# A change to a kernel

A Trainium2 kernel in raw Bass. Each change is traced through the code before it is run; then its result is given, and at the end why.

## The inputs

From the reference program:

~~~python
D_MODEL = 1024
BATCH = 1
SEQ = 2048
DEPTH = 1
DEC_BATCH = 8
DEC_SEQ = 8
PAST_LEN = 16384
PAGE_SIZE = 128
MIX_WIDTH = D_MODEL
POOL_WIDTH = MIX_WIDTH // 2
SSM_WIDTH = MIX_WIDTH - POOL_WIDTH
POOL_WINDOWS = (2, 4, 8, 16)
N_POOL_GROUPS = len(POOL_WINDOWS)
POOL_GROUP = POOL_WIDTH // N_POOL_GROUPS
POOL_BUF = max(POOL_WINDOWS) - 1
SSM_GROUP = 16
N_SSM_GROUPS = SSM_WIDTH // SSM_GROUP
SSM_STATE = 64
DT_MIN = 1e-3
DT_MAX = 1e-1
N_EXPERT_GROUPS = 4
EXPERTS_PER_GROUP = 4
N_EXPERTS = N_EXPERT_GROUPS * EXPERTS_PER_GROUP
EXPERT_TOP_K = 2
EXPERT_HIDDEN = 256
N_MOD = 6
EPS = 1e-6
kernel_name = 'hybrid_pool_s5_hmoe_adaln_step'
~~~

The reference program's inputs, by name, type and shape:

~~~text
x_prompt: float32 [1, 2048, 1024]
x_sample: float32 [8, 8, 1024]
c_prompt: float32 [1, 1024]
c_sample: float32 [8, 1024]
state_pool: float32 [1, 8, 15, 512]
state_ssm_re: float32 [1, 8, 32, 64]
state_ssm_im: float32 [1, 8, 32, 64]
w_ada: float32 [1, 1024, 6144]
b_ada: float32 [1, 6144]
norm1_g: float32 [1, 1024]
w_in: float32 [1, 1024, 1024]
pool_w: float32 [1, 4, 128, 128]
pool_scale: float32 [1, 512]
ssm_a_re: float32 [1, 32, 64]
ssm_a_im: float32 [1, 32, 64]
ssm_log_dt: float32 [1, 32]
ssm_b_re: float32 [1, 32, 64, 16]
ssm_b_im: float32 [1, 32, 64, 16]
ssm_c_re: float32 [1, 32, 16, 64]
ssm_c_im: float32 [1, 32, 16, 64]
ssm_d: float32 [1, 32, 16]
glu_w: float32 [1, 512, 512]
glu_b: float32 [1, 512]
w_out: float32 [1, 1024, 1024]
norm2_g: float32 [1, 1024]
router_w1: float32 [1, 1024, 4]
router_b1: float32 [1, 4]
router_w2: float32 [1, 4, 1024, 4]
router_b2: float32 [1, 4, 4]
exp_w_gate: float32 [1, 16, 1024, 256]
exp_w_up: float32 [1, 16, 1024, 256]
exp_w_down: float32 [1, 16, 256, 1024]
final_norm_g: float32 [1024]
~~~

## The kernel

This version passes the check below. Parts that the changes do not touch are left out, as marked.

~~~python
from contextlib import ExitStack
import numpy as np
import concourse.bass as bass
from concourse import mybir
F32 = mybir.dt.float32
F32R = mybir.dt.float32r
I32 = mybir.dt.int32
ALU = mybir.AluOpType
ACT = mybir.ActivationFunctionType
AX_X = mybir.AxisListType.X
P = 128
D = 1024
KD = D // P
HALF = D // 2
QH = HALF // P
TP = 2048
NSEQ = 8
LSEQ = 8
TS = NSEQ * LSEQ
TOK = TP + TS
ROWS = NSEQ + 1
BLK = 512
NBLK = TP // BLK
TPB = BLK // P
# ... lines 25 to 30 stand in the diff
PAIRS = G // 2
BUF = 15
WINDOWS = (2, 4, 8, 16)
NE = 16
EPG = 4
FH = 256
NT = (TOK + P - 1) // P
EPS = 1e-6
MAXT = (2 * TOK + NE * (P - 1)) // P // 2 * 2
class Chain:
    def __init__(self, eng, sem):
        self.eng, self.sem, self.base, self.n = eng, sem, 0, 0
    def link(self, ins):
        self.n += 1
        ins.then_inc(self.sem, 1)
        self.eng.wait_ge(self.sem, self.base + self.n)
class Core:
    def __init__(self, nc, stack):
        self.nc, self.stack, self.stage = nc, stack, "all"
        self.own = []
    def sb(self, stack, name, shape, dt=F32):
        return stack.enter_context(self.nc.sbuf_tensor(f"{self.stage}_{name}", shape, dt))
    def ps(self, stack, name, shape):
        return stack.enter_context(self.nc.psum_tensor(f"{self.stage}_{name}", shape, F32))
    def sem(self, name):
        self.own.append(self.nc.alloc_semaphore(name=name))
        return self.own[-1]
    def clear_semaphores(self):
        self.nc.clear_and_free_semaphores(self.own)
        self.nc.all_engine_barrier()
        self.own = []
    def dram(self, name, shape, dt=F32):
        return self.nc.dram_tensor(name, shape, dt).ap()
def matmul3(pe, out, l_hi, l_lo, r_hi, r_lo, start, stop):
    pe.matmul(out, l_hi, r_hi, start=start, stop=False)
    pe.matmul(out, l_lo, r_hi, start=False, stop=False)
    return pe.matmul(out, l_hi, r_lo, start=False, stop=stop)
def adaln_first(k, a, s1, w_hi, w_lo, xraw, A1, B1):
    nc = k.nc
    k.stage = "adaln_first"
    with ExitStack() as st:
        c_sb = k.sb(st, "c_sb", [ROWS, D])
        cs = k.sb(st, "cs", [ROWS, D])
        brow = k.sb(st, "brow1", [ROWS, 2 * D])
        modA = k.sb(st, "modA", [ROWS, 2 * D])
        n1col = k.sb(st, "n1col", [P, KD])
        raw = k.sb(st, "raw1", [P, 2, KD, BLK])
        psT = k.ps(st, "psT1", [P, KD * ROWS])
        psB = k.ps(st, "psB1", [P, 2, BLK])
        psC = k.ps(st, "psC1", [P, 2 * KD * ROWS])
        c_in, small_in, silu_done, ct_ps, ada_mm, ada_row, modt_ps, modt_sb, w1_hi, w1_lo, ident_ok = [
            k.sem(n) for n in ("c_in", "small_in1", "silu_done", "ct_ps", "ada_mm", "ada_row", "modt_ps",
                               "modt_sb", "w1_hi", "w1_lo", "ident_ok")]
        raw_in = [k.sem(f"raw1_in{i}") for i in range(2)]
        NA = 2 * D // BLK
        with nc.Block() as block:
            @block.sync
            def _(sp):
                sp.dma_start(c_sb[0:1, :], a["c_prompt"]).then_inc(c_in, 16)
                sp.dma_start(c_sb[1:ROWS, :], a["c_sample"]).then_inc(c_in, 16)
                sp.dma_start(brow[:], a["b_ada"][:, 0:2 * D].broadcast_to([ROWS, 2 * D])).then_inc(small_in, 16)
                sp.dma_start(n1col[:], a["norm1_g"][0].rearrange("(k p) -> p k", p=P),
                             allow_slow_non_contiguous=True).then_inc(small_in, 16)
                ada = a["w_ada"][0].rearrange("(k p) n -> p k n", p=P)
                w_in = a["w_in"][0].rearrange("(k p) n -> p k n", p=P)
                for j in range(NA + 2):
                    if 2 <= j < NA + 2:
                        sp.wait_ge(ada_mm, j - 1)
                    src = ada[:, :, j * BLK:(j + 1) * BLK] if j < NA else w_in[:, :, (j - NA) * BLK:(j - NA + 1) * BLK]
                    sp.dma_start(raw[:, j % 2], src).then_inc(raw_in[j % 2], 16)
# ... lines 101 to 103 left out
            def _(pool):
# ... lines 105 to 109 left out
            def _(act):
# ... lines 111 to 116 left out
            def _(pe):
# ... lines 118 to 138 left out
            def _(dve):
# ... lines 140 to 148 left out
                dve.scalar_tensor_tensor(out=A1[:], in0=psC[:, KD * ROWS:].rearrange("p (k r) -> p k r", r=ROWS),
                                         scalar=1.0, in1=n1col[:].unsqueeze(2).broadcast_to([P, KD, ROWS]),
# ... lines 151 to 155 left out
def in_projection(k, a, s1, w_hi, w_lo, xraw, A1, B1, u_pool, u_ssm):
    nc = k.nc
    k.stage = "in_projection"
    with ExitStack() as st:
# ... lines 160 to 177 left out
        with nc.Block() as block:
            @block.sync
            def _(sp):
                for u in range(2):
                    sp.sem_inc(ust_out[u], 16)
                def stores(b, w):
                    for m in range(KD):
                        sp.wait_ge(u_evac, UE0 + 8 * b + m + 1)
                        sp.sem_inc(s1["store_go"], 1)
                        if m < QH:
                            dst = u_pool[m * P:(m + 1) * P, bass.ds(b * BLK, w)]
                            sp.dma_start(dst, ust[:, m % 2, 0:w]).then_inc(ust_out[m % 2], 16)
                        else:
                            c0 = NSEQ + b * (BLK // STEP) if w == BLK else 0
                            dst = u_ssm[(m - QH) * P:(m - QH + 1) * P, :, bass.ds(c0, w // STEP)]
                            sp.dma_start(dst, ust[:, m % 2, 0:w].rearrange("p (s c) -> p s c", s=STEP)
# ... lines 194 to 207 left out
            def _(act):
# ... lines 209 to 249 left out
            def _(dve):
# ... lines 251 to 283 left out
                for t in range(KD):
# ... lines 285 to 287 left out
                    dve.tensor_tensor(h, ps, A1[:, t, 1:ROWS].unsqueeze(2).broadcast_to([P, NSEQ, LSEQ]),
                                      ALU.mult).then_inc(s1["hs"], 1)
                    dve.wait_ge(s1["hs"], t + 1)
                    dve.tensor_tensor(h, h, B1[:, t, 1:ROWS].unsqueeze(2).broadcast_to([P, NSEQ, LSEQ]),
# ... lines 292 to 294 left out
            def _(pe):
# ... lines 296 to 318 left out
                    for m in range(KD):
                        product(b, m, BLK, b & 1)
                        for t in t_steps(m):
                            turn(b + 1, t, P, TPB)
                for m in range(KD):
                    product(NBLK - 1, m, BLK, (NBLK - 1) % 2)
                    for t in t_steps(m):
                        turn(NBLK, t, TS, 1)
                for m in range(KD):
                    product(NBLK, m, TS, NBLK % 2)
TWO_PI = 6.283185307179586
TWO_PI_HI = 6.28125
TWO_PI_MID = float(np.float32(TWO_PI - TWO_PI_HI))
TWO_PI_LO = TWO_PI - TWO_PI_HI - TWO_PI_MID
LN2 = 0.6931471805599453
LN2_HI = 0.693359375
LN2_LO = LN2 - LN2_HI
EXP_C = [1 / 5040, 1 / 720, 1 / 120, 1 / 24, 1 / 6, 1 / 2, 1.0]
ROUND = 12582912.0
ADA_W = 128
ADA_FIRST = 2 * D
ADA_N = (6 * D - ADA_FIRST) // ADA_W
ZP = BUF + TP
ZS = BUF + LSEQ
def mixers(k, a, o, mod_d, u_pool, u_ssm, mix_d, g_d):
    nc = k.nc
    k.stage = "mixers"
    with ExitStack() as st:
        U = k.sb(st, "U", [P, G, NCH])
        H = k.sb(st, "H", [P, 2, PAIRS, NCH + 1])
        scratch = k.sb(st, "scratch", [P, 2, 2, PAIRS * P])
        T = k.sb(st, "T", [P, G, P])
        VB = k.sb(st, "VB", [P, 2, PAIRS, P])
        CL = k.sb(st, "CL", [P, 2, PAIRS, (STEP + 1) * GH])
        raw = k.sb(st, "raw3", [P, 2, KD, ADA_W])
        brow = k.sb(st, "brow3", [1, 2, ADA_W])
        ones = k.sb(st, "ones3", [1, ROWS])
        modrow = k.sb(st, "modrow", [ROWS, 2, ADA_W])
        z = k.sb(st, "z", [P, 3, ZP])
        zs = k.sb(st, "zs", [P, QH, NSEQ, ZS])
        ws = k.sb(st, "ws", [P, 2, NSEQ, ZS])
        pooled_s = k.sb(st, "pooled_s", [P, TS])
        yst = k.sb(st, "yst", [P, 2, NCH])
        pst = k.sb(st, "pst", [P, 2, BLK])
        pw = k.sb(st, "pw", [P, QH, P])
        pscale = k.sb(st, "pscale", [P, QH])
        cnt_i = k.sb(st, "cnt_i", [P, 16], I32)
        cnt = k.sb(st, "cnt", [P, QH + 1, 16])
        B = k.sb(st, "B", [P, 2, PAIRS, GH])
        Bb = k.sb(st, "Bb", [P, 2, PAIRS, GH])
        C = k.sb(st, "C", [P, 2, PAIRS, GH])
        h0 = k.sb(st, "h0", [P, 2, NSEQ, PAIRS])
# ... lines 371 to 376 stand in the diff
        crow = Hf[0:GH, 0:2 * G * NS].rearrange("h (a n) -> h a n", a=2)
        o1 = 2 * G * NS
        arow = Hf[0:PAIRS, o1:o1 + 3 * P].rearrange("k (a n) -> k a n", a=3)
        dtrow = Hf[0:PAIRS, o1 + 3 * P:o1 + 3 * P + 4]
        o2 = o1 + 3 * P + 4
        h0row = Hf[:, o2:o2 + 2 * P].rearrange("p (a n) -> p a n", a=2)
        o3 = o2 + 2 * P
        sprow = Hf[0:NSEQ * BUF, o3:o3 + HALF]
        o4 = o3 + HALF
        nprow = Hf[0:TS, o4:o4 + 2 * HALF].rearrange("p (a n) -> p a n", a=2)
        o5 = o4 + 2 * HALF
        ztail = Hf[:, o5:o5 + QH * BUF].rearrange("p (q j) -> p q j", q=QH)
        o6 = o5 + QH * BUF
        zsrow = Hf[:, o6:o6 + QH * TS].rearrange("p (q j) -> p q j", q=QH)
        WB = scratch[:, 0].rearrange("p a (k n) -> p a k n", k=PAIRS)
        tmp = scratch[:, 1]
        KK = scratch[0:GH, 1].rearrange("h a n -> h (a n)").rearrange("h (g n) -> h g n", g=G)
        E = scratch[:].rearrange("p a b n -> p (a b n)").rearrange("p (a k c) -> p a k c", a=2, k=PAIRS)
        rt = VB[:].rearrange("p a k n -> p (a k n)").rearrange("p (t k c) -> p t k c", t=8, k=2)
        finrow = rt[:, 6].rearrange("p k (a n) -> p (k a) n", n=P)
        psA = k.ps(st, "psA3", [P, 2, BLK])
        psX = k.ps(st, "psX3", [P, 4, BLK])
        psP = k.ps(st, "psP3", [P, 2, BLK])
        names = ("tab_in", "c3_in", "h0_in", "sp_in", "pw_in", "u3_in", "zs_in", "z_in", "dt_row",
                 "x_fill", "x_evac", "ada2_mm", "a_evac", "arg", "sins", "wb_ready", "cl_ready",
                 "kk_diag", "t_zero", "t_in", "dve3", "pool3", "cnt_i_ok", "cnt_ok", "pooled", "p_mm", "p_evac",
                 "h_ready", "h_fix", "np_out", "fin_out", "b3_in", "d3_in", "ones_ok", "z_head", "zt_in")
        s = {n: k.sem(n) for n in names}
        raw_in = [k.sem(f"raw3_in{i}") for i in range(2)]
        mod_out = [k.sem(f"mod_out{i}") for i in range(2)]
        y_out = [k.sem(f"y_out{i}") for i in range(2)]
        p_out = [k.sem(f"p_out{i}") for i in range(2)]
        order = ["hist", "C", "h0", "np_s", "np_p", "tab"] + [f"VB{i}" for i in range(8)] + \
            [f"KK{i}" for i in range(8)] + [f"V{i}" for i in range(2 * PAIRS)] + [f"Y{i}" for i in range(G)] + \
            ["fin_p", "fin_s"]
        at = {n: i for i, n in enumerate(order)}
        PB = [(j * BLK, BLK) for j in range(NBLK)] + [(TP, TS)]
        with nc.Block() as block:
            @block.sync
            def _(sp):
                for i, n in enumerate(("ssm_a_re", "ssm_a_im")):
                    sp.dma_start(arow[:, i, :], a[n][0].rearrange("(k g) p -> k (g p)", g=2)).then_inc(s["tab_in"], 16)
                sp.dma_start(dtrow[:, 0:2], a["ssm_log_dt"][0].rearrange("(k g) -> k g", g=2)).then_inc(s["tab_in"], 16)
                for i, n in enumerate(("ssm_c_re", "ssm_c_im")):
                    sp.dma_start(crow[:, i, :].rearrange("h (g p) -> h g p", g=G),
                                 a[n][0].rearrange("g h p -> h g p")).then_inc(s["c3_in"], 16)
                for i, n in enumerate(("ssm_b_re", "ssm_b_im")):
                    sp.dma_start(B[:, i], a[n][0].rearrange("(k g) p h -> (g p) k h", g=2)).then_inc(s["b3_in"], 16)
                sp.dma_start(sprow, a["state_pool"][0].rearrange("b j c -> (b j) c")).then_inc(s["sp_in"], 16)
                for i, n in enumerate(("state_ssm_re", "state_ssm_im")):
                    sp.dma_start(h0row[:, i, :], a[n][0].rearrange("b (k g) p -> (b k) (g p)", g=2)
                                 ).then_inc(s["h0_in"], 16)
# ... lines 429 to 439 left out
                ada = a["w_ada"][0].rearrange("(k p) n -> p k n", p=P)
                def ada_load(j, u):
                    c0 = sp.snap((j + u) * ADA_W + ADA_FIRST) if not isinstance(j, int) else (j + u) * ADA_W + ADA_FIRST
                    sp.wait_ge(s["ada2_mm"], j + u + 1)
                    sp.dma_start(raw[:, u], ada[:, :, bass.ds(c0, ADA_W)]).then_inc(raw_in[u], 16)
# ... lines 445 to 447 left out
                for i in range(STEP):
                    sp.dma_start(U[i * GH:(i + 1) * GH, :, :],
                                 u_ssm[:, STEP - 1 - i, :].rearrange("(g h) c -> h g c", h=GH)).then_inc(s["u3_in"], 16)
# ... lines 451 to 454 left out
            def _(pool):
# ... lines 456 to 461 left out
                pool.wait_ge(s["x_evac"], at["hist"] + 1)
                for q, w in enumerate(WINDOWS):
# ... lines 464 to 470 left out
                    while lag < w:
# ... lines 472 to 490 left out
            def _(pe):
# ... lines 492 to 494 left out
                def slot(n):
                    i = at[n]
                    if i >= 4:
                        pe.wait_ge(s["x_evac"], i - 3)
                    return psX[:, i % 4, :]
                def ada(j0, j1):
                    with pe.Fori(j0, j1 - 1, 2) as j:
                        for u in range(2):
                            pe.wait_ge(raw_in[u], 16 * j + 32)
                            pe.wait_ge(s["a_evac"], j + u + 1)
                            out = psA[0:ROWS, u, 0:ADA_W]
                            for t in range(KD):
                                pe.matmul(out, k.cT[:, t, :], raw[:, u, t, :], start=t == 0, stop=False)
                            pe.matmul(out, ones[0:1, :], brow[0:1, u, :], start=False, stop=True
                                      ).then_inc(s["ada2_mm"], 1)
                def pooled_product(q):
                    pe.wait_ge(s["pw_in"], 32)
                    pe.wait_ge(s["pooled"], 2 * q + 2)
                    src = z[:, 1 + q % 2]
                    for j, (c0, w) in enumerate(PB):
                        n = 5 * q + j
                        if n >= 2:
                            pe.wait_ge(s["p_evac"], n - 1)
                        rhs = src[:, BUF + c0:BUF + c0 + w] if w == BLK else pooled_s[:]
                        pe.matmul(psP[:, n % 2, 0:w], pw[:, q, :], rhs, start=True, stop=True).then_inc(s["p_mm"], 1)
                pe.wait_ge(s["sp_in"], 16)
                x = slot("hist")
                nh = NSEQ * BUF
                for q in range(QH):
                    mm = pe.transpose(x[:, q * nh:(q + 1) * nh], sprow[:, q * P:(q + 1) * P], idt[0:nh, 0:nh])
                mm.then_inc(s["x_fill"], 1)
                pe.wait_ge(s["c3_in"], 32)
                x = slot("C")
                for i in range(2):
                    for p in range(PAIRS):
                        c0 = (i * PAIRS + p) * GH
                        mm = pe.transpose(x[:, c0:c0 + GH], crow[:, i, p * P:(p + 1) * P], idt[0:GH, 0:GH])
                mm.then_inc(s["x_fill"], 1)
                pe.wait_ge(s["h0_in"], 32)
                x = slot("h0")
                for i in range(2):
                    mm = pe.transpose(x[:, i * P:(i + 1) * P], h0row[:, i, :], idt[:])
                mm.then_inc(s["x_fill"], 1)
                pe.wait_ge(s["zt_in"], 32)
                x = slot("np_s")
                for q in range(QH):
                    mm = pe.transpose(x[0:TS, q * P:(q + 1) * P], zsrow[:, q, :], idt[:])
                mm.then_inc(s["x_fill"], 1)
                x = slot("np_p")
                for q in range(QH):
                    mm = pe.transpose(x[0:BUF, q * P:(q + 1) * P], ztail[:, q, :], idt[:])
                mm.then_inc(s["x_fill"], 1)
                pe.wait_ge(s["dt_row"], 1)
                x = slot("tab")
                for i in range(3):
# ... lines 550 to 556 stand in the diff
                    x = slot(f"VB{f}")
                    for j in range(4):
                        i, p = divmod(4 * f + j, PAIRS)
                        mm = pe.transpose(x[:, j * P:(j + 1) * P], WB[:, i, p, :], idt[:])
                    mm.then_inc(s["x_fill"], 1)
                pe.wait_ge(s["cl_ready"], 1)
                for f in range(8):
                    x = slot(f"KK{f}")
                    for j in range(4):
                        p, g2 = 4 * (f // 2) + j, f % 2
                        r = slice(NS * g2, NS * g2 + NS)
                        for i in range(2):
                            mm = pe.matmul(x[0:GH, j * P:(j + 1) * P], Bb[r, i, p, :], CL[r, i, p, 0:P],
                                           start=i == 0, stop=i == 1)
                    mm.then_inc(s["x_fill"], 1)
                pooled_product(1)
                pe.wait_ge(s["u3_in"], 16 * STEP)
                for p in range(PAIRS):
                    for i in range(2):
                        x = slot(f"V{2 * p + i}")
                        for g2 in range(2):
# ... lines 578 to 583 stand in the diff
                pe.wait_ge(s["t_in"], 16 * STEP)
                for g in range(G):
                    p, g2 = divmod(g, 2)
                    pe.wait_ge(s["h_ready"], g // 4 + 1)
                    x = slot(f"Y{g}")[:, 0:NCH]
                    r = slice(NS * g2, NS * g2 + NS)
                    pe.matmul(x, T[:, g, :], U[:, g, :], start=True, stop=False)
                    for i in range(2):
                        mm = pe.matmul(x, CL[r, i, p, GH:], H[r, i, p, 0:NCH], start=False, stop=i == 1)
                    mm.then_inc(s["x_fill"], 1)
                x = slot("fin_p")
                for i in range(2):
                    mm = pe.transpose(x[0:PAIRS, i * P:(i + 1) * P], H[:, i, :, NCH], idt[:])
                mm.then_inc(s["x_fill"], 1)
                x = slot("fin_s")
                for i in range(2):
                    mm = pe.transpose(x[:, i * P:(i + 1) * P], fin_s[:, i].rearrange("p b k -> p (b k)"), idt[:])
                mm.then_inc(s["x_fill"], 1)
            @block.scalar
            def _(act):
                act.sem_inc(s["a_evac"], 2)
                for u in range(2):
                    act.sem_inc(mod_out[u], 16)
                def evac(n, out, rows=P, w=BLK, func=None, f=None):
                    i = at[n]
                    act.wait_ge(s["x_fill"], i + 1)
                    x = psX[0:rows, i % 4, 0:w]
                    if f:
                        x = f(x)
                    (act.activation(out, x, func) if func else act.copy(out, x)).then_inc(s["x_evac"], 1)
                def ada(j0, j1):
                    with act.Fori(j0, j1 - 1, 2) as j:
                        for u in range(2):
                            c0 = act.snap((j + u) * ADA_W + ADA_FIRST)
                            act.wait_ge(mod_out[u], 8 * j + 16)
                            act.wait_ge(s["ada2_mm"], j + u + 3)
                            act.copy(modrow[:, u, :], psA[0:ROWS, u, 0:ADA_W]).then_inc(s["a_evac"], 1)
                            act.wait_ge(s["a_evac"], j + u + 3)
                            act.dma_start(mod_d[:, bass.ds(c0, ADA_W)], modrow[:, u, :]).then_inc(mod_out[u], 16)
                def pooled_out(q):
                    for j, (c0, w) in enumerate(PB):
                        n = 5 * q + j
                        act.wait_ge(s["p_mm"], n + 1)
                        if n >= 2:
                            act.wait_ge(p_out[n % 2], 16 * (n // 2))
                        act.activation(pst[:, n % 2, 0:w], psP[:, n % 2, 0:w], ACT.Copy,
                                       scale=pscale[:, q:q + 1]).then_inc(s["p_evac"], 1)
                        act.wait_ge(s["p_evac"], n + 1)
                        act.dma_start(mix_d[q * P:(q + 1) * P, c0:c0 + w], pst[:, n % 2, 0:w]).then_inc(p_out[n % 2], 16)
                evac("hist", zs[:, :, :, 0:BUF],
                     w=QH * NSEQ * BUF, f=lambda x: x.rearrange("p (q b j) -> p q b j", q=QH, b=NSEQ))
                evac("C", C[:].rearrange("p a k h -> p (a k h)"))
                evac("h0", h0[:].rearrange("p a b k -> p (a b k)"), w=2 * P)
                evac("np_s", nprow[:, 0, :], rows=TS)
                evac("np_p", nprow[0:BUF, 1, :], rows=BUF)
                evac("tab", sm[:, 0:3, :].rearrange("p a k -> p (a k)"), w=3 * PAIRS)
# ... lines 640 to 650 stand in the diff
                    evac(f"VB{f}", VB[:, i, p:p + 4, :].rearrange("p k n -> p (k n)"))
                for f in range(8):
                    evac(f"KK{f}", KK[:, 8 * (f // 2) + f % 2:8 * (f // 2) + 8:2, :], rows=GH,
                         f=lambda x: x.rearrange("h (g n) -> h g n", n=P))
                act.wait_ge(s["kk_diag"], 1)
                act.wait_ge(s["t_zero"], 1)
                for i in range(STEP):
                    t = STEP - 1 - i
                    act.dma_start(T[i * GH:(i + 1) * GH, :, t * GH:P], KK[:, :, 0:P - t * GH]).then_inc(s["t_in"], 16)
                pooled_out(1)
                act.wait_ge(s["np_out"], 48)
# ... lines 662 to 667 stand in the diff
                for g in range(G):
                    if g >= 2:
                        act.wait_ge(y_out[g % 2], 16 * (g // 2))
                    evac(f"Y{g}", yst[:, g % 2, :], w=NCH, func=ACT.Gelu_apprx_tanh)
                    act.wait_ge(s["x_evac"], at[f"Y{g}"] + 1)
                    act.dma_start(g_d[g * GH:(g + 1) * GH, :, :].rearrange("h t c -> t h c"),
                                  yst[:, g % 2, :]).then_inc(y_out[g % 2], 16)
                evac("fin_p", finrow[0:PAIRS, 0:2, :].rearrange("p a n -> p (a n)"), rows=PAIRS, w=2 * P)
                evac("fin_s", finrow[:, 2:4, :].rearrange("p a n -> p (a n)"), w=2 * P)
                act.wait_ge(s["x_evac"], at["fin_s"] + 1)
                for i, n in enumerate(("re", "im")):
                    act.dma_start(o[n + "_p"][0, 0].rearrange("(k g) p -> k (g p)", g=2), finrow[0:PAIRS, i, :]
                                  ).then_inc(s["fin_out"], 16)
                    act.dma_start(o[n + "_s"][0].rearrange("b (k g) p -> (b k) (g p)", g=2), finrow[:, 2 + i, :]
                                  ).then_inc(s["fin_out"], 16)
                act.wait_ge(s["fin_out"], 64)
                for u in range(2):
                    act.wait_ge(y_out[u], 16 * (G // 2))
                    act.wait_ge(p_out[u], 16 * 10)
                    act.wait_ge(mod_out[u], 16 * (1 + ADA_N // 2))
            @block.vector
            def _(dve):
                ch = Chain(dve, s["dve3"])
                tt, ts, stt = dve.tensor_tensor, dve.tensor_scalar, dve.scalar_tensor_tensor
                def exp(out, x, t, ti):
                    ch.link(ts(t[0], x, 1.0 / LN2, ROUND, ALU.mult, ALU.add))
                    ch.link(ts(t[0], t[0], ROUND, None, ALU.subtract))
                    ch.link(stt(out=t[1], in0=t[0], scalar=-LN2_HI, in1=x, op0=ALU.mult, op1=ALU.add))
                    ch.link(stt(out=t[1], in0=t[0], scalar=-LN2_LO, in1=t[1], op0=ALU.mult, op1=ALU.add))
                    ch.link(ts(ti, t[0], 127.0, 1.0, ALU.add, ALU.max))
                    ch.link(ts(ti, ti, 23, None, ALU.logical_shift_left))
                    ch.link(ts(t[2], t[1], EXP_C[0], None, ALU.mult))
                    for c in EXP_C[1:]:
                        ch.link(stt(out=t[2], in0=t[2], scalar=c, in1=t[1], op0=ALU.add, op1=ALU.mult))
                    ch.link(stt(out=out, in0=t[2], scalar=1.0, in1=ti.bitcast(F32), op0=ALU.add, op1=ALU.mult))
                dve.wait_ge(s["tab_in"], 48)
                exp(dtrow[:, 2:4], dtrow[:, 0:2], [sm[0:PAIRS, j, 0:2] for j in (20, 21, 22)],
                    sm[0:PAIRS, 23, 0:2].bitcast(I32))
                dve.tensor_copy(arow[:, 2, :].rearrange("k (g p) -> k g p", g=2),
                                dtrow[:, 2:4].unsqueeze(2).broadcast_to([PAIRS, 2, NS])).then_inc(s["dt_row"], 1)
                dve.wait_ge(s["cnt_i_ok"], 1)
                ch.link(dve.tensor_copy(cnt[:, QH, :], cnt_i[:]))
                for q, w in enumerate(WINDOWS):
                    ins = ts(cnt[:, q, :], cnt[:, QH, :], float(w), None, ALU.min)
                ch.link(ins)
                dve.reciprocal(cnt[:, 0:QH, :], cnt[:, 0:QH, :]).then_inc(s["cnt_ok"], 1)
                dve.wait_ge(s["x_evac"], at["tab"] + 1)
                S = [sm[:, i, :] for i in range(24)]
                tt(S[3], S[0], S[2], ALU.mult)
                ch.link(tt(S[4], S[1], S[2], ALU.mult))
                ch.link(ts(S[11], S[4], 1.0 / TWO_PI, ROUND, ALU.mult, ALU.add))
# ... lines 719 to 735 left out
                def cmul(outr, outi, ar, ai, br, bi, t, neg_i=False):
                    tt(t[0], ar, br, ALU.mult)
                    tt(t[1], ai, bi, ALU.mult)
                    tt(t[2], ar, bi, ALU.mult)
                    ch.link(tt(t[3], ai, br, ALU.mult))
                    tt(outr, t[0], t[1], ALU.subtract)
                    if neg_i:
                        ch.link(stt(out=outi, in0=t[2], scalar=-1.0, in1=t[3], op0=ALU.mult, op1=ALU.subtract))
                    else:
                        ch.link(tt(outi, t[2], t[3], ALU.add))
                m = 1
                while m < STEP:
                    bc = [PW[:, i, m:m + 1, :].broadcast_to([P, m, PAIRS]) for i in range(2)]
                    t4 = [tmp[:, 0, j * STEP * PAIRS:j * STEP * PAIRS + m * PAIRS].rearrange("p (m k) -> p m k", m=m)
                          for j in range(4)]
                    cmul(PW[:, 0, m + 1:2 * m + 1, :], PW[:, 1, m + 1:2 * m + 1, :], PW[:, 0, 1:m + 1, :],
                         PW[:, 1, 1:m + 1, :], bc[0], bc[1], t4)
                    m *= 2
                ch.link(ts(S[12], R(1), 1.0, None, ALU.subtract))
                tt(S[13], S[0], S[0], ALU.mult)
                ch.link(tt(S[14], S[1], S[1], ALU.mult))
                ch.link(tt(S[13], S[13], S[14], ALU.add))
                ch.link(dve.reciprocal(S[13], S[13]))
                tt(S[14], S[12], S[0], ALU.mult)
                tt(S[15], I(1), S[1], ALU.mult)
                tt(S[16], I(1), S[0], ALU.mult)
                ch.link(tt(S[17], S[12], S[1], ALU.mult))
                tt(S[14], S[14], S[15], ALU.add)
                ch.link(tt(S[16], S[16], S[17], ALU.subtract))
                tt(S[14], S[14], S[13], ALU.mult)
                ch.link(tt(S[15], S[16], S[13], ALU.mult))
                dve.wait_ge(s["b3_in"], 32)
                kb = [S[14 + i].unsqueeze(2).broadcast_to([P, PAIRS, GH]) for i in range(2)]
                NB = PAIRS * GH
                t4 = [tmp[:, 0, j * NB:(j + 1) * NB].rearrange("p (k h) -> p k h", k=PAIRS) for j in range(4)]
                cmul(Bb[:, 0], Bb[:, 1], B[:, 0], B[:, 1], kb[0], kb[1], t4)
                for hp in range(2):
                    ks = slice(8 * hp, 8 * hp + 8)
                    n = 8 * P
                    t4 = [tmp.rearrange("p a n -> p (a n)")[:, j * n:(j + 1) * n].rearrange("p (k t h) -> p k t h", k=8, h=GH)
                          for j in range(4)]
                    pb = [PW[:, i, 0:STEP, ks].rearrange("p t k -> p k t").unsqueeze(3).broadcast_to([P, 8, STEP, GH])
                          for i in range(2)]
                    bb = [Bb[:, i, ks].unsqueeze(2).broadcast_to([P, 8, STEP, GH]) for i in range(2)]
                    wo = [WB[:, i, ks].rearrange("p k (t h) -> p k t h", h=GH) for i in range(2)]
                    cmul(wo[0], wo[1], pb[0], pb[1], bb[0], bb[1], t4)
                dve.sem_inc(s["wb_ready"], 1)
                dve.wait_ge(s["x_evac"], at["C"] + 1)
                for hp in range(4):
                    ks = slice(4 * hp, 4 * hp + 4)
                    n = 4 * (STEP + 1) * GH
                    t4 = [tmp.rearrange("p a n -> p (a n)")[:, j * n:(j + 1) * n].rearrange("p (k t h) -> p k t h", k=4, h=GH)
                          for j in range(4)]
                    pb = [PW[:, i, :, ks].rearrange("p t k -> p k t").unsqueeze(3).broadcast_to([P, 4, STEP + 1, GH])
                          for i in range(2)]
                    cb = [C[:, i, ks].unsqueeze(2).broadcast_to([P, 4, STEP + 1, GH]) for i in range(2)]
                    co = [CL[:, i, ks].rearrange("p k (t h) -> p k t h", h=GH) for i in range(2)]
                    cmul(co[0], co[1], pb[0], pb[1], cb[0], cb[1], t4, neg_i=True)
                dve.sem_inc(s["cl_ready"], 1)
# ... lines 795 to 802 stand in the diff
                    ch.link(tt(t0, t0, t1, ALU.add))
                    ch.link(ts(t0, t0, -0.5, 1.5, ALU.mult, ALU.add))
# ... lines 805 to 835 stand in the diff
                cmul(fin_t[:, 0], fin_t[:, 1], h0[:, 0], h0[:, 1], p8[0], p8[1], t4)
                for i in range(2):
                    ins = tt(fin_s[:, i], fin_t[:, i], H[:, i, :, 1:NSEQ + 1].rearrange("p k b -> p b k"), ALU.add)
                ch.link(ins)
                for i in range(2):
                    dve.tensor_copy(H[:, i, :, 0:NSEQ].rearrange("p k b -> p b k"), h0[:, i])
                    ins = dve.memset(H[:, i, :, NSEQ:NSEQ + 1], 0.0)
                ch.link(ins)
                n0, PER = ch.n, 8
                with dve.Fori(0, PAIRS - 1, 2) as p0:
                    ch.base, ch.n = p0 * (PER // 2) + n0, 0
                    hr, hi = [H[:, i, bass.ds(p0, 2), NSEQ + 1:NCH + 1] for i in range(2)]
                    er, ei = [E[:, i, bass.ds(p0, 2), :] for i in range(2)]
                    t = [rt[:, j] for j in range(4)]
                    tt(t[0], hr, er, ALU.mult)
                    tt(t[1], hi, ei, ALU.mult)
                    tt(t[2], hi, er, ALU.mult)
                    ch.link(tt(t[3], hr, ei, ALU.mult))
                    tt(hr, t[0], t[1], ALU.add)
                    ch.link(tt(hi, t[2], t[3], ALU.subtract))
                    for j in range(2):
                        rho = sm[:, 6, bass.ds(p0 + j, 1)].broadcast_to([P, PCH])
                        for i in range(2):
                            row = H[:, i, bass.ds(p0 + j, 1), NSEQ + 1:NCH + 1].rearrange("p a c -> p (a c)")
                            ch.link(dve.tensor_tensor_scan(rt[:, 4 + i, j, :], rho, row, 0.0, ALU.mult, ALU.add))
                    gr, gi = rt[:, 4], rt[:, 5]
                    tt(t[0], gr, er, ALU.mult)
                    tt(t[1], gi, ei, ALU.mult)
                    tt(t[2], gr, ei, ALU.mult)
                    ch.link(tt(t[3], gi, er, ALU.mult))
                    tt(hr, t[0], t[1], ALU.subtract)
                    ch.link(tt(hi, t[2], t[3], ALU.add))
                    dve.sem_inc(s["h_ready"], 1)
                assert ch.n == PER
def glu(k, a, g_d, mix_d, wo_hi, wo_lo):
    nc = k.nc
    k.stage = "glu"
    CB = BLK // STEP
    with ExitStack() as st:
        gw = k.sb(st, "gw", [P, QH, HALF])
        gw_hi = k.sb(st, "gw_hi", [P, QH, HALF], F32R)
        gw_lo = k.sb(st, "gw_lo", [P, QH, HALF], F32R)
        gb = k.sb(st, "gb", [P, QH])
        gf = k.sb(st, "gf", [P, 2, QH, BLK])
        g_hi = k.sb(st, "g_hi", [P, 2, QH, BLK], F32R)
        g_lo = k.sb(st, "g_lo", [P, 2, QH, BLK], F32R)
        sg = k.sb(st, "sg", [P, 2, BLK])
        mo = k.sb(st, "mo", [P, 2, BLK])
        wraw = k.sb(st, "wraw", [P, 2, KD, BLK // 2])
        psG = k.ps(st, "psG", [P, 2, BLK])
        gw_in, gb_in, gw_h, gw_l, ghi, glo, g_mm, sg_done, mo_done, wo_h, wo_l = [
            k.sem(n) for n in ("gw_in", "gb_in", "gw_h", "gw_l", "ghi", "glo", "g_mm", "sg_done", "mo_done",
# ... lines 888 to 892 left out
        with nc.Block() as block:
# ... lines 894 to 899 left out
            def _(sp):
# ... lines 901 to 911 left out
            def _(pool):
# ... lines 913 to 924 left out
            def _(act):
# ... lines 926 to 948 left out
            def _(dve):
# ... lines 950 to 971 left out
            def _(pe):
# ... lines 973 to 985 left out
def out_projection(k, a, mod_d, mix_d, x2_d, h2_d, wo_hi, wo_lo, lg):
# ... lines 987 to 989 left out
    with ExitStack() as st:
# ... lines 991 to 1016 left out
        LAST = NT - 1
        mixv = mix_d.rearrange("(k p) n -> p k n", p=P)
        x_s = a["x_sample"].rearrange("b t d -> (b t) d")
        with nc.Block() as block:
            @block.sync
            def _(sp):
                for i, (dst, c0) in enumerate(((g1, 2 * D), (sh2, 3 * D), (a2, 4 * D))):
                    sp.dma_start(dst[:, 0, :], mod_d[0:1, c0:c0 + D].broadcast_to([P, D])).then_inc(rows_in, 16)
                    sp.dma_start(dst[0:TS, 1, :], mod_d[1:ROWS, c0:c0 + D].unsqueeze(1)
                                 .broadcast_to([NSEQ, LSEQ, D])).then_inc(rows_in, 16)
                sp.dma_start(n2[:], a["norm2_g"].broadcast_to([P, D])).then_inc(rows_in, 16)
# ... lines 1028 to 1031 left out
                sp.dma_start(rb[:, 0:4], a["router_b1"].broadcast_to([P, 4])).then_inc(rw_in, 16)
                sp.dma_start(rb[:, 4:NR], a["router_b2"].rearrange("a g e -> a (g e)").broadcast_to([P, NE])
# ... lines 1034 to 1066 left out
            def _(act):
# ... lines 1068 to 1098 left out
            def _(dve):
# ... lines 1100 to 1151 left out
            def _(pe):
# ... lines 1153 to 1189 left out
def routing(k, lg, R):
    nc = k.nc
    k.stage = "routing"
    with ExitStack() as st:
        sb = lambda n, s, d=F32: k.sb(st, n, s, d)
# ... lines 1195 to 1215 left out
        E = sb("E", [P, 2, NT, 4, 4])
        M = sb("M", [P, NT, NE])
        pre = sb("pre", [P, NT + 1, NE])
        base = sb("base", [P, NT, NE])
# ... lines 1220 to 1240 left out
        with nc.Block() as block:
            @block.gpsimd
            def _(pool):
# ... lines 1244 to 1250 left out
            def _(act):
# ... lines 1252 to 1256 left out
            def _(dve):
# ... lines 1258 to 1262 left out
                b4 = lambda x: x.unsqueeze(2).broadcast_to([P, NT, 4])
# ... lines 1264 to 1268 left out
                pr = prio[:].unsqueeze(1).broadcast_to([P, NT, 4])
# ... lines 1270 to 1281 left out
                tt(l2s[:], lg[:, :, 4:20].rearrange("p t (g e) -> p t g e", g=4),
                   ohg[:].unsqueeze(3).broadcast_to([P, NT, 4, 4]), ALU.mult)
# ... lines 1284 to 1291 left out
                for i in range(2):
                    tt(E[:, i], ohg[:].unsqueeze(3).broadcast_to([P, NT, 4, 4]),
                       oh[:, i].unsqueeze(2).broadcast_to([P, NT, 4, 4]), ALU.mult)
                    ch.link(dve.memset(E[TS:P, i, NT - 1:NT], 0.0))
                Ef = [E[:, i].rearrange("p t g e -> p t (g e)") for i in range(2)]
# ... lines 1297 to 1321 left out
                tt(base[:], base[:], n_f[:].unsqueeze(1).broadcast_to([P, NT, NE]), ALU.add)
# ... lines 1323 to 1330 left out
                b2 = lambda x, n: x.unsqueeze(3).broadcast_to([P, NT, 2, n])
                tt(J[:], b2(row_f[:], P), io_f[:].unsqueeze(1).unsqueeze(1).broadcast_to([P, NT, 2, P]), ALU.is_equal)
                tt(A[:, 1], b2(col_f[:], NCOL), io_f[:, 0:NCOL].unsqueeze(1).unsqueeze(1)
                   .broadcast_to([P, NT, 2, NCOL]), ALU.is_equal)
                tt(A[:, 0], A[:, 1], tk_f[:].unsqueeze(2).unsqueeze(2).broadcast_to([P, NT, 2, NCOL]), ALU.mult)
# ... lines 1336 to 1341 left out
                io3 = io_f[0:1, 0:NCOL].unsqueeze(2).broadcast_to([1, NCOL, NE])
                tt(te[:], io3, end_f[0:1, :].unsqueeze(1).broadcast_to([1, NCOL, NE]), ALU.is_ge)
                red(tf[:, 0, :], te[:], ALU.add)
                ts(tf[:, 0, :], tf[:, 0, :], float(NE - 1), None, ALU.min)
                tt(te[:], io3, st_f[0:1, :].unsqueeze(1).broadcast_to([1, NCOL, NE]), ALU.is_equal)
# ... lines 1347 to 1352 left out
            def _(pe):
# ... lines 1354 to 1363 left out
def experts(k, a, h2_d, o_d, R):
# ... lines 1365 to 1367 left out
    with ExitStack() as st:
# ... lines 1369 to 1403 left out
        with nc.Block() as block:
            @block.sync
            def _(sp):
# ... lines 1407 to 1434 left out
            def _(pool):
# ... lines 1436 to 1450 left out
            def _(act):
# ... lines 1452 to 1518 left out
            def _(dve):
# ... lines 1520 to 1576 left out
            def _(pe):
# ... lines 1578 to 1633 left out
def combine(k, a, o, x2_d, o_d, mod_d, pos):
    nc = k.nc
    k.stage = "combine"
    LAST = NT - 1
    NB = 4
    with ExitStack() as st:
# ... lines 1640 to 1652 left out
        with nc.Block() as block:
            @block.sync
            def _(sp):
                sp.dma_start(g2[:, 0, :], mod_d[0:1, 5 * D:6 * D].broadcast_to([P, D])).then_inc(rows_in, 16)
                sp.dma_start(g2[0:TS, 1, :], mod_d[1:ROWS, 5 * D:6 * D].unsqueeze(1).broadcast_to([NSEQ, LSEQ, D])
                             ).then_inc(rows_in, 16)
                sp.dma_start(gn[:], a["final_norm_g"].unsqueeze(0).broadcast_to([P, D])).then_inc(rows_in, 16)
                y_s = o["y_sample"].rearrange("b t d -> (b t) d")
                for t in range(NT + NB):
# ... lines 1662 to 1667 left out
                    if s >= 0:
                        sp.wait_ge(y_done, s + 1)
                        u, rows = s % NB, P if s < LAST else TS
                        dst = o["y_prompt"][0, s * P:(s + 1) * P, :] if s < LAST else y_s
                        sp.dma_start(dst, y[0:rows, u, :]).then_inc(y_out[u], 16)
# ... lines 1673 to 1675 left out
            def _(pool):
# ... lines 1677 to 1685 left out
            def _(act):
# ... lines 1687 to 1694 left out
            def _(dve):
# ... lines 1696 to 1767 left out
def kernel(**inputs):
# ... lines 1769 to 1777 left out
    return tuple(r.results[0]["out_" + n] for n, _ in _OUTS)
~~~

## The check

Each version is built for the chip and then run in the instruction-level simulator with its race detector on. The run must end, and the outputs must be finite and agree with the reference within bounds. A version can fail by a data race, a semaphore race, a deadlock, NaN or inf, wrong values, a read of memory that it has not written, or a refusal by the build. The simulator fills memory that was never written with NaN and refuses most reads of bytes that still belong to an earlier tile. The race detector takes semaphore waits and drains, with what follows from them, as order. Queue order serves between TensorE's matmuls and transposes, except in the row-tile case below; on another engine it does not order a compute instruction's write after an earlier compute instruction's read, whatever the distance. It also counts as data races, when nothing orders them, two engines on one PSUM bank and 32-partition quadrant, reads included; two matmuls from different row tiles of one tiling mode into one bank and quadrant; and two Pool instructions in which different Q7 cores both read or both write the same 16 partitions, the cores being counted from each operand's start partition. A wait on an engine's compute instruction covers its earlier compute instructions. Most reads of SBUF or PSUM bytes last written under another tensor's name are refused, padding included.

## Change 1, to the kernel above

~~~diff
--- before.py
+++ after.py
@@ -25,6 +25,7 @@
 STEP = 8
 NCH = TOK // STEP
 PCH = TP // STEP
+LOG_CH = PCH.bit_length() - 1
 G = 32
 GH = 16
 NS = 64
@@ -371,6 +372,8 @@
         fin_s = k.sb(st, "fin_s", [P, 2, NSEQ, PAIRS])
         PW = k.sb(st, "PW", [P, 2, STEP + 1, PAIRS])
         sm = k.sb(st, "sm", [P, 24, PAIRS])
+        ph = B[:].rearrange("p a k h -> p (a k h)")[:, 0:(LOG_CH + 2) * 2 * PAIRS].rearrange(
+            "p (j a k) -> p j a k", j=LOG_CH + 2, a=2)
         dskip = k.sb(st, "dskip", [GH, G])
         dd = yst[:].rearrange("p a c -> p (a c)")[0:GH, 0:G * GH].rearrange("h (g e) -> h g e", g=G)
         Hf = H[:].rearrange("p a b c -> p (a b c)")
@@ -550,7 +553,6 @@
                     mm = pe.transpose(x[:, i * PAIRS:(i + 1) * PAIRS], arow[:, i, :], idt[0:PAIRS, 0:PAIRS])
                 mm.then_inc(s["x_fill"], 1)
                 ada(0, 8)
-                ada(8, 16)
                 pooled_product(0)
                 pe.wait_ge(s["wb_ready"], 1)
                 for f in range(8):
@@ -578,6 +580,7 @@
                             mm = pe.matmul(x[NS * g2:NS * g2 + NS, 0:NCH], VB[:, i, p, NS * g2:NS * g2 + NS],
                                            U[:, 2 * p + g2, :], start=True, stop=True)
                         mm.then_inc(s["x_fill"], 1)
+                ada(8, 16)
                 pooled_product(2)
                 pooled_product(3)
                 ada(16, 32)
@@ -640,11 +643,10 @@
                 act.wait_ge(s["x_evac"], at["np_p"] + 1)
                 act.dma_start(o["pool_s"][0, :, BUF - LSEQ:BUF, :], nprow[:, 0, :]).then_inc(s["np_out"], 16)
                 act.dma_start(o["pool_p"][0, 0], nprow[0:BUF, 1, :]).then_inc(s["np_out"], 16)
-                ada(0, 8)
                 act.wait_ge(s["arg"], 1)
                 act.activation(sm[:, 9, :], sm[:, 7, :], ACT.Sin)
                 act.activation(sm[:, 10, :], sm[:, 8, :], ACT.Sin).then_inc(s["sins"], 1)
-                ada(8, 16)
+                ada(0, 8)
                 pooled_out(0)
                 for f in range(8):
                     i, p = divmod(4 * f, PAIRS)
@@ -662,6 +664,7 @@
                 for p in range(PAIRS):
                     for i in range(2):
                         evac(f"V{2 * p + i}", H[:, i, p, 1:NCH + 1], w=NCH)
+                ada(8, 16)
                 pooled_out(2)
                 pooled_out(3)
                 ada(16, 32)
@@ -795,8 +798,6 @@
                 dve.wait_ge(s["d3_in"], 16)
                 ch.link(tt(dd, dskip[:].unsqueeze(2).broadcast_to([GH, G, GH]),
                            k.ident[0:GH, 0:GH].unsqueeze(1).broadcast_to([GH, G, GH]), ALU.mult))
-                dve.wait_ge(s["x_evac"], at["KK7"] + 1)
-                tt(KK[:, :, 0:GH], KK[:, :, 0:GH], dd, ALU.add).then_inc(s["kk_diag"], 1)
                 def unit(r, i, t0, t1):
                     tt(t0, r, r, ALU.mult)
                     ch.link(tt(t1, i, i, ALU.mult))
@@ -805,31 +806,27 @@
                     tt(r, r, t0, ALU.mult)
                     ch.link(tt(i, i, t0, ALU.mult))
                 t4 = S[16:20]
-                cmul(S[20], S[21], S[10], S[9], S[10], S[9], t4)
-                unit(S[20], S[21], S[16], S[17])
-                for _ in range(2):
-                    cmul(S[22], S[23], S[20], S[21], S[20], S[21], t4)
-                    unit(S[22], S[23], S[16], S[17])
-                    dve.tensor_copy(S[20], S[22])
-                    ch.link(dve.tensor_copy(S[21], S[23]))
+                src = (S[10], S[9])
+                for j in range(LOG_CH + 2):
+                    dst = (ph[:, j, 0, :], ph[:, j, 1, :])
+                    cmul(dst[0], dst[1], src[0], src[1], src[0], src[1], t4)
+                    unit(dst[0], dst[1], S[16], S[17])
+                    src = dst
+                dve.wait_ge(s["x_evac"], at["KK7"] + 1)
+                tt(KK[:, :, 0:GH], KK[:, :, 0:GH], dd, ALU.add).then_inc(s["kk_diag"], 1)
                 dve.wait_ge(s["t_in"], 16 * STEP)
-                dve.tensor_copy(E[:, 0, :, 0], S[20])
-                ch.link(dve.tensor_copy(E[:, 1, :, 0], S[21]))
+                dve.tensor_copy(E[:, 0, :, 0], ph[:, 2, 0, :])
+                ch.link(dve.tensor_copy(E[:, 1, :, 0], ph[:, 2, 1, :]))
                 dve.wait_ge(s["x_evac"], at[f"V{2 * PAIRS - 1}"] + 1)
                 vb = VB[:].rearrange("p a k n -> p (a k n)")
-                m = 1
-                while m < PCH:
+                for j in range(LOG_CH):
+                    m = 2 ** j
                     hm = min(m, 64)
                     for c0 in range(0, m, hm):
-                        t4 = [vb[:, j * 1024:j * 1024 + PAIRS * hm].rearrange("p (k c) -> p k c", k=PAIRS) for j in range(4)]
-                        bc = [S[20 + i].unsqueeze(2).broadcast_to([P, PAIRS, hm]) for i in range(2)]
+                        t4 = [vb[:, i * 1024:i * 1024 + PAIRS * hm].rearrange("p (k c) -> p k c", k=PAIRS) for i in range(4)]
+                        bc = [ph[:, 2 + j, i, :].unsqueeze(2).broadcast_to([P, PAIRS, hm]) for i in range(2)]
                         cmul(E[:, 0, :, m + c0:m + c0 + hm], E[:, 1, :, m + c0:m + c0 + hm], E[:, 0, :, c0:c0 + hm],
                              E[:, 1, :, c0:c0 + hm], bc[0], bc[1], t4)
-                    cmul(S[22], S[23], S[20], S[21], S[20], S[21], S[16:20])
-                    unit(S[22], S[23], S[16], S[17])
-                    dve.tensor_copy(S[20], S[22])
-                    ch.link(dve.tensor_copy(S[21], S[23]))
-                    m *= 2
                 p8 = [PW[:, i, STEP:STEP + 1, :].broadcast_to([P, NSEQ, PAIRS]) for i in range(2)]
                 t4 = [vb[:, j * P:(j + 1) * P].rearrange("p (b k) -> p b k", b=NSEQ) for j in range(4)]
                 fin_t = vb[:, 4 * P:6 * P].rearrange("p (a b k) -> p a b k", a=2, b=NSEQ)
~~~

### Trace

Step 1. The hunks in order.
- Constants: adds `LOG_CH = PCH.bit_length() - 1`.
- Buffers: `ph`, a view over the SBUF tensor `B`, shape [P, LOG_CH + 2, 2, PAIRS].
- PE: `ada(8, 16)` leaves its place before `pooled_product(0)`.
- PE: `ada(8, 16)` returns after the V products. Touches `psA`, `raw`, `brow`, `raw_in`, `a_evac`, `ada2_mm`.
- ACT: `ada(0, 8)` goes behind the two Sin activations; `ada(8, 16)` leaves. Touches `arg`, `sins`, `modrow`, `mod_out`.
- ACT: `ada(8, 16)` returns after the V evacuations.
- DVE: the KK7 wait and the `kk_diag` add leave the place before `unit`.
- DVE: the phase powers are all computed early into `ph`; the KK add follows; E column 0 comes from `ph[:, 2]`; the doubling loop reads `ph[:, 2 + j]` and drops its own squaring and its use of S[20..23].

Step 2. Does `ph` fit, and is it legal? PCH = 2048 // 8 = 256, whose bit_length is 9, so LOG_CH = 8. The view takes (8 + 2) * 2 * 16 = 320 columns. `B` has 2 * 16 * 16 = 512. The regrouping "p (j a k)" with j = 10, a = 2 gives k = 16. Each `ph[:, j, a, :]` is [128, 16] fp32 in SBUF, starting at partition 0, as the S rows do. No space is added.

Step 3. Are the old contents of `B` dead before `ph` is written? `B` is loaded by two DMAs on `b3_in`, and DVE has `dve.wait_ge(s["b3_in"], 32)`. Its printed readers are the four products in `cmul(Bb[:, 0], Bb[:, 1], B[:, 0], B[:, 1], ...)`. The fourth is `ch.link(tt(t[3], ai, br, ALU.mult))`, whose wait covers the earlier three. PE reads `Bb`, not `B`. All `ph` writes come after the WB and CL products. The bytes stay under the name `B`, so no foreign-name read arises.

Step 4. Values of the chain. Entry j = 0 squares (S[10], S[9]), the Sin results for cosine and sine as the old code paired them, giving angle 2θ. j = 1 gives 4θ, j = 2 gives 8θ, and j = 9 gives 1024θ. The old code had one squaring and then two, so S[20] was 8θ when copied to E column 0; `ph[:, 2]` equals that. In the doubling loop, j = 0 has m = 1 and factor `ph[:, 2]` = 8θ, so E[1] = 16θ. j = 1 has m = 2 and factor 16θ: E[2] = 24θ, E[3] = 32θ. j = 4 has m = 16 and factor `ph[:, 6]` = 128θ. j = 7 has m = 128, with c0 = 0 and 64, factor `ph[:, 9]` = 1024θ, and fills columns 128 to 255. The old factors were the same, m by m. The last index 9 was written by `range(LOG_CH + 2)`.

Step 5. Is any DVE dependency left to queue order, which the Trainium skill's Vector page says does not make a read-after-write safe? In each trip `cmul` links t[3] before reading t[0..3], then links `outi`, which covers `outr`. `unit` links t1, then t0 twice, and its last link `ch.link(tt(i, i, t0, ALU.mult))` covers the write of r. The next trip overwrites S[16..19], whose readers are all behind that link. Entries of `ph` are fresh at each j, so no write-after-read arises there from one trip to the next.

In the doubling loop, does removing the squaring remove a needed wait? `cmul` on E ends in a link, so the next trip's reads of E and rewrites of the `vb` temporaries are ordered. The temporaries are 16 * 64 = 1024 columns each, four of them 4096, exactly VB's 2 * 16 * 128. The comprehensions use `i` inside and leave the outer `j` alone.

Step 6. The moved KK add. `KK` lies in `scratch[:, 1]`, the same bytes as `tmp`. Do the `ph` trips use `tmp`? They use S[10], S[9], S[16:20] and `ph` only. The add still waits `at["KK7"] + 1`, and `dd` was linked before the trips. `dd` lives in `yst`; ACT writes `yst` in the Y phase, after its own `act.wait_ge(s["kk_diag"], 1)`, so the read of `dd` is finished. E column 0 is written after `t_in` reaches 128, which follows the T DMAs that ACT issues after `kk_diag`. The add is therefore ordered before the E write.

Could `kk_diag` now be late enough to lock? DVE's `ph` trips wait only on DVE's own chain, and KK7 is evacuated by ACT ahead of its `kk_diag` wait.

Step 7. ACT and PE early order. PE runs tab, `ada(0, 8)`, `pooled_product(0)`, VB, KK, `pooled_product(1)`, V, `ada(8, 16)`, products 2 and 3, `ada(16, 32)`, Y. ACT runs tab, Sin, `ada(0, 8)`, out 0, VB, KK, out 1, V, `ada(8, 16)`, outs 2 and 3, `ada(16, 32)`, Y. The orders match. With `ada(0, 8)` now behind `act.wait_ge(s["arg"], 1)`, PE may stop at j = 2, where it needs `a_evac` 3 against the initial 2. DVE's printed waits before the range reduction are `tab_in`, `cnt_i_ok` and `x_evac` for tab, and the tab evacuation precedes the Sins on ACT. None needs `ada`, so ACT gets through. The lines that raise `arg` are left out, but they lie in DVE's stream at that point.

Step 8. The counters of `ada`. They are absolute in j. At j = 8, u = 0: PE waits `raw_in[0]` 160 and `a_evac` 9; the initial 2 plus 8 evacuations is 10. ACT waits `ada2_mm` 11 and `mod_out[0]` 80, which is 16 + 4 * 16. At j = 30, u = 1: `a_evac` 32, of 33 then available. Only the position of the calls moved, so the wait values still match the counts; whether they are reached depends on the orders of steps 7 and 9.

Step 9. SP is the serious suspicion: V needs `u3_in` at 128, and SP issues the U loads after something in lines 445 to 447. If SP had to push loads of tiles 8 to 15 first, they would need `ada2_mm` from `ada(8, 16)`, which now comes after V, and that would lock. `raw_in` must rise by 32 per tile (`16 * j + 32`, j stepping by 2), so a `brow` load must complete `ada_load`, taking at least line 445. Two lines then remain, 446 and 447, before the U loop. `ada_load` has an `isinstance(j, int)` branch, which asks for a call with an integer j; a two-line `for u` loop over `ada_load(0, u)` fits, and a three-line dynamic loop with its nested u does not. Lines 451 to 453 have room for the remaining loop. That reading puts the U loads ahead of any wait on later tiles. The lines themselves are not shown, so this rests on the count.

Step 10. PSUM. `psA`, `psX` and `psP` are separate tensors of 2, 4 and 2 banks. `ada(8, 16)` uses `psA` under the same `a_evac` and `ada2_mm` handshake, so no new bank sharing appears.

Step 11. Weighing. No certain fault was found. The remaining risk is the unseen SP order of step 9, a possible deadlock. The riskiest new access is the write of `ph` over `B`, closed by the link on t[3] in the `Bb` product. The forecast is that the version passes.

Verdict before the run: it passes the check (chance of passing: 88 in 100).

### Result

The version passed the check.

## Why change 1 passed

A near version was refused by the build:

~~~text
AssertionError: ran out of SBUF while allocating tensor mixers_ph (dt.float32[128, 10, 2, 16]); need 1280B, have 1056B (base=228288, top=229344)
  line 1772, in kernel: hybrid_step(nc, a, o)
  line 1748, in hybrid_step: mixers(k, a, o, mod_d, u_pool, u_ssm, mix_d, g_d)
  line 375, in mixers: ph = k.sb(st, "ph", [P, LOG_CH + 2, 2, PAIRS])
  line 53, in sb: return stack.enter_context(self.nc.sbuf_tensor(f"{self.stage}_{name}", shape, dt))
~~~

From that version to this one:

~~~diff
--- before.py
+++ after.py
@@ -373,5 +373,6 @@
         PW = k.sb(st, "PW", [P, 2, STEP + 1, PAIRS])
         sm = k.sb(st, "sm", [P, 24, PAIRS])
-        ph = k.sb(st, "ph", [P, LOG_CH + 2, 2, PAIRS])
+        ph = B[:].rearrange("p a k h -> p (a k h)")[:, 0:(LOG_CH + 2) * 2 * PAIRS].rearrange(
+            "p (j a k) -> p j a k", j=LOG_CH + 2, a=2)
         dskip = k.sb(st, "dskip", [GH, G])
         dd = yst[:].rearrange("p a c -> p (a c)")[0:GH, 0:G * GH].rearrange("h (g e) -> h g e", g=G)
~~~

The place most easily broken is room for `ph`. It needs (8 + 2) * 2 * 16 = 320 fp32 columns, or 1280 B per partition. The near version allocated it with `ph = k.sb(st, "ph", [P, LOG_CH + 2, 2, PAIRS])`, and the build refused: "need 1280B, have 1056B", short by 224 B. The message supplies the deciding rule: an SBUF tensor must fit the bytes left at its allocation.

Here `ph` is a view of `B`, whose 2 * 16 * 16 = 512 columns are 2048 B, so nothing is allocated. That is sound only because `B` is dead by then. Its DMAs are covered by `dve.wait_ge(s["b3_in"], 32)`. Its printed readers are the four products of the `Bb` `cmul`, and `ch.link(tt(t[3], ai, br, ALU.mult))` waits for the fourth, which covers the earlier ones. PE reads `Bb`. The checker's rule that a wait on a compute instruction covers earlier compute instructions on that engine closes this reuse.

The values agree too: `ph[:, 2]` is 8θ, as the old `S[20]` was, and `ph[:, 9]` is 1024θ for the last doubling. The moved KK addition still precedes the T DMAs through `kk_diag`. The pass shows nothing about a chip; that is not run.

The trace in hindsight. The forecast was right. Steps 2 and 3 decided it: 320 of 512 columns, no new allocation, and all readers of `B` behind a link. The near version's refusal confirms that the space saved in step 2 was needed. Step 9 inferred the order of the U loads from the number of left-out lines, and step 7 left the raising of `arg` to unseen code; the pass settles that neither deadlocks in the simulator. Step 8's waits recount: 160, 9 against 10, 11, 80, and 32 against 33.

To carry over. When a scratch array is laid over an earlier tensor to save SBUF, compare its bytes with that tensor's, and find the wait that ends the last read of the old contents before the first new write.
